# Hybrid block: state-space scan and top-k attention, gated, merged, normalised

A Trainium2 kernel in Tile, and a series of changes to it. Each change is traced through the code, then its result is given.

The kernel normalises 2048 tokens in 16 row tiles, splits values and weights into fp16 high and low parts, and projects them on TensorE into PSUM section by section. One branch runs a convolution and a chunked scan; the other picks at most 256 keys per row, writes masks to DRAM and runs attention in `att_A` and `att_B`. `att_B` feeds `pend`, and `pv` feeds `plo`; `pv` and `pv_lo` accumulate the value products in `po`, `pv_lo` divides and gates them, and `tail` scales and transposes the row for `fin_M`, whose result goes to `fin_O`. Generators interleave these streams in code order. The framework adds every semaphore, gives each tile its slot at its first write and releases it after all its accessors.

## The inputs

The reference program's inputs, by name, type and shape:

~~~text
x: float32 [1, 2048, 1024]
positions: int32 [1, 2048]
norm_w: float32 [1, 1024]
w_in: float32 [1, 1024, 6228]
gate_bias: float32 [1, 2048]
conv_w: float32 [1, 4, 1536]
conv_b: float32 [1, 1536]
dt_bias: float32 [1, 16]
a_log: float32 [1, 16]
d_skip: float32 [1, 16]
ssm_norm_w: float32 [1, 1024]
w_branch_a: float32 [1, 512, 1024]
w_branch_b: float32 [1, 1024, 1024]
w_out: float32 [1, 1024, 1024]
final_norm_w: float32 [1024]
~~~

## The kernel

This version passes the check below. Parts that the changes do not touch are left out, as marked.

~~~python
import math
from contextlib import ExitStack
import numpy as _np
import concourse.bass as bass
import concourse.tile as tile
from concourse import mybir
from concourse.masks import make_identity
FT = mybir.dt.float32
F16 = mybir.dt.float16
BF = mybir.dt.bfloat16
I32 = mybir.dt.int32
U8 = mybir.dt.uint8
I8 = mybir.dt.int8
AF = mybir.ActivationFunctionType
OP = mybir.AluOpType
AX = mybir.AxisListType
PSUM = bass.MemoryType.PSUM
DRAM = bass.MemoryType.DRAM
P = 128
S = 2048
D = 1024
NT = S // P
KC = D // P
H = 8
G = 2
HD = 64
IH = 4
NH = 16
SG = 4
TOPK = 256
EPS = 1e-6
C_Q, C_K, C_V, C_ZA, C_QI = 0, 512, 640, 768, 1280
C_ZB, C_XB, C_BB, C_CB, C_DT, C_GT = 1604, 2628, 3652, 3908, 4164, 4180
TINY = 2.0 ** -126
BIG = 3.0e38
def MARK(label):
    pass
def _chain(*gens):
    for g in gens:
        yield from g
def _run_all(gen):
    while True:
        try:
            next(gen)
        except StopIteration as e:
            return e.value
def _take(gen, n):
    for _ in range(n):
        try:
            yield next(gen)
        except StopIteration:
            return
# ... lines 53 to 95 left out
T_MIN = 14.0
SC15 = 16.0
NE = 6
TK = 380.0
NTK = 162
PRE = 4
MO = 4
ZM = 28
TLP = 0
XG = (0,), (1,), (2, 3)
SQE = "AVAA"
SPE = "PAAA"
TRE = "VA", "VA", "VA", "VA"
GB0 = 0
ORD = 'x0', 'p', 'b', 'x1', 'x2', 'x3', 'x'
EK = 4
PRE2 = 8
PNK = 3
PLD = 2
SQ0 = 5
PF0 = 6
NA = 2
LAG = 3
PB = 3
SPY = 2.0
QY = 0.3
PHA = 4
PL_ = 2
PQ_ = 2
PM = 0
XO = 0
PA_ = 6
A_F = 1.2
XT = 2.0, 8.0
DVE0 = 1000.0
T_OPS = 1.5
T_CNT = 4.5
F_FIN = 1.0
def hybrid_block(ctx, tc, a, out, dbg=None):
    nc = tc.nc
    V, A, PL, PE, SP = nc.vector, nc.scalar, nc.gpsimd, nc.tensor, nc.sync
    def pool(name, bufs, **kw):
        return ctx.enter_context(tc.tile_pool(name=name, bufs=bufs, **kw))
# ... lines 139 to 144 left out
    xp = xctx.enter_context(tc.tile_pool(name="xp", bufs=1))
    wpA = xctx.enter_context(tc.tile_pool(name="wpA", bufs=1))
    sctx = ExitStack()
    wsA = sctx.enter_context(tc.tile_pool(name="wsA", bufs=1))
    xsctx = ExitStack()
    xs = xsctx.enter_context(tc.tile_pool(name="xs", bufs=1))
    psc = ExitStack()
    psA = psc.enter_context(tc.tile_pool(name="psA", bufs=3, space=PSUM))
    psT = psc.enter_context(tc.tile_pool(name="psT", bufs=3, space=PSUM))
    psL = psc.enter_context(tc.tile_pool(name="psL", bufs=2, space=PSUM))
    def accps(shape, dt=FT):
        return psA.tile(shape, dt, name="acc", tag="acc")
    def trps(shape, dt=FT):
        return psT.tile(shape, dt, name="trp", tag="trp")
    def lgps0(shape, dt=FT):
        return psL.tile(shape, dt, name="lgp", tag="lgp")
    lgps = lgps0
    used = []
    wsc = cst.tile([P, 2 * 32], I32, name="wsc")
    wns = cst.tile([P, 32, KC], FT, name="wns")
    def pow2(f2, name):
        t = sm.tile([P, 1], I32, name=name + "t", tag="p2t")
# ... lines 167 to 177 left out
    def rsqrt(v, n, name, pool_):
        y = pool_.tile([P, n], FT, name=name + "y", tag="rsy")
        t = pool_.tile([P, n], FT, name=name + "t", tag="rst")
        yi = y.bitcast(I32)
        V.tensor_scalar(yi, v.bitcast(I32), 1, None, OP.logical_shift_right)
        V.tensor_scalar(yi, yi, -1.0, float(0x5F3759DF), OP.mult, OP.add)
        for _ in range(3):
            V.tensor_tensor(t, y, y, OP.mult)
            V.scalar_tensor_tensor(t, t, -0.5, v, OP.mult, OP.mult)
            V.scalar_tensor_tensor(y, t, 1.5, y, OP.add, OP.mult)
        return y
    def rsqrt_h(vh, name, pool_):
        y = pool_.tile([P, 1], FT, name=name + "y", tag="rsy")
        t = pool_.tile([P, 1], FT, name=name + "t", tag="rst")
        yi = y.bitcast(I32)
        V.tensor_scalar(yi, vh.bitcast(I32), 1, None, OP.logical_shift_right)
        V.tensor_scalar(yi, yi, -1.0, float(0x5F3759DF - 0x400000 - 2 ** 31), OP.mult, OP.add)
        for _ in range(3):
            V.tensor_scalar(t, y, y, vh, OP.mult, OP.mult)
            V.tensor_scalar(y, t, 1.5, y, OP.subtract, OP.mult)
        return y
    def weights_g(src, n, kc, name, stage, wp, wtag, junk=None):
        st = stage.tile([P, kc, n], FT, name=name + "w", tag="st")
        o = 0
        for sr in (src if isinstance(src, list) else [src]):
            SP.dma_start(st[:, :, o:o + sr.shape[1]], sr.rearrange("(c p) n -> p c n", p=P))
            o += sr.shape[1]
        yield 5.0
        if junk is None:
            hi = wp.tile([P, kc, n], F16, name=name + "hi", tag=wtag + "hi")
            lo = wp.tile([P, kc, n], F16, name=name + "lo", tag=wtag + "lo")
        ac = sm.tile([P, 1], FT, name=name + "a", tag="wac")
        A.activation(lo if junk is None else junk[0], st, AF.Square, accum_out=ac)
        yield 2.5
        if junk is not None:
            hi = wp.tile([P, kc, n], F16, name=name + "hi", tag=wtag + "hi")
            lo = wp.tile([P, kc, n], F16, name=name + "lo", tag=wtag + "lo")
        pf = trps([P, 1])
        PE.matmul(pf, mxn, ac, start=True, stop=True)
        f2 = sm.tile([P, 1], FT, name=name + "f", tag="wf2")
        V.tensor_copy(f2, pf)
        s, inv = pow2(f2, name)
        ns = wns[:, len(used) - 1, :kc]
        V.tensor_scalar(ns, nw, s, None, OP.mult)
        sc = [ns[:, c:c + 1] for c in range(kc)]
        for c in range(kc):
            PL.tensor_scalar(hi[:, c], st[:, c], sc[c], 0.0, OP.mult, OP.add)
            V.scalar_tensor_tensor(lo[:, c], st[:, c], sc[c], hi[:, c], OP.mult, OP.subtract)
            yield 0.45
        return hi, lo, s, inv
    def load_bc(pr2, ws):
        MARK("ssdW")
        w = yield from weights_g([w_d[:, C_BB + 128 * pr2:C_BB + 128 * pr2 + 128], w_d[:, C_CB + 128 * pr2:C_CB + 128 * pr2 + 128]],
                                 256, KC, f"bc{pr2}", ws, wpA, "w0")
        W["bc", pr2] = w[0], w[1], conv_scale(w[3], 8 + pr2, 2, 2, f"cwb{pr2}")
    def load_x(g, ws):
        MARK("ssdW")
        w = yield from weights_g(w_d[:, C_XB + 256 * g:C_XB + 256 * g + 256], 256, KC, f"x{g}", ws, (wpA, wpB)[g % 2], f"w{1 + 2 * (g % 2)}")
        W["x", g] = w[0], w[1], conv_scale(w[3], 2 * g, 2, 1, f"cwx{g}")
    W = {}
    ictx = ExitStack()
    wpB = ictx.enter_context(tc.tile_pool(name="wpB", bufs=1))
    sctx0 = ExitStack()
    p0 = sctx0.enter_context(tc.tile_pool(name="p0", bufs=4))
    wsS = sctx0.enter_context(tc.tile_pool(name="wsS", bufs=2))
    MARK("xT")
    xts = [p0.tile([P, D], FT, name="xt") for _ in range(4)]
    gb, gx = load_bc(0, wsS), load_x(0, wsS)
    par = xs.tile([P, P], FT, name="par")
    V.memset(par, 0.0)
    wrm = sm.tile([P, 1], FT, name="wrm")
# ... lines 249 to 256 left out
    id16 = cst.tile([P, P], F16, name="id16")
    make_identity(nc, id16)
    id32 = xs.tile([P, P], FT, name="id32")
    make_identity(nc, id32)
    ones = cst.tile([P, P], FT, name="ones")
    V.memset(ones, 1.0)
    triu = xs.tile([P, P], FT, name="triu")
    V.memset(triu, 1.0)
    PL.affine_select(triu, triu, pattern=[[1, P]], compare_op=OP.is_ge, fill=0.0, base=0, channel_multiplier=-1)
    parT = cst.tile([P, P], FT, name="parT")
    cw, cb_, nw, snw = parT[:, 0:48], parT[:, 48:60], parT[:, 60:68], parT[:, 68:76]
    sq16 = sm.tile([P, 16], FT, name="sq16")
    mx = cst.tile([P, 2], FT, name="mx")
    mxn = cst.tile([P, P], FT, name="mxn")
# ... lines 271 to 278 left out
    cs = xp.tile([P, NT, 16], FT, name="cs")
    sn = xp.tile([P, NT, 16], FT, name="sn")
    xh = xp.tile([P, KC, S], F16, name="xh")
    xl = xp.tile([P, KC, S], F16, name="xl")
# ... lines 283 to 311 left out
    def xstart():
        ss = [p0.tile([P, n], FT, name=f"ssb{k}") for k, n in enumerate(len(q) for q in XG)]
        th = [p0.tile([P, D], F16, name="th") for _ in range(4)]
        tl = [p0.tile([P, D], F16, name="tl") for _ in range(4)]
        def sq(k, o):
            if SQE[k] == "A":
                A.activation(th[k], xts[k], AF.Square, accum_out=o)
            else:
                V.tensor_tensor_reduce(th[k], xts[k], xts[k], 1.0, 0.0, OP.mult, OP.add, o)
# ... lines 321 to 338 left out
        for j, q in enumerate(XG):
            for n, k in enumerate(q):
                sq(k, ss[j][:, n:n + 1])
            one = 0.5 if len(q) == 1 else 1.0
            V.tensor_scalar(ss[j], ss[j], one * 2.0 ** -20 / D, one * EPS * 2.0 ** -20, OP.mult, OP.add)
            r = rsqrt_h(ss[j], f"xb{j}", p0) if len(q) == 1 else rsqrt(ss[j], len(q), f"xb{j}", p0)
            if j == 0:
                next(gb)
            if j == 1:
                next(gx)
            if j == 0 and GB0:
                _run_all(gb)
            for n, k in enumerate(q):
# ... lines 352 to 359 left out
    def xtile(i, p0):
        MARK("xT")
        xt = p0.tile([P, D], FT, name="xt")
        SP.dma_start(xt, x_d[i * P:(i + 1) * P])
        ss = p0.tile([P, 1], FT, name="ss")
        th = p0.tile([P, D], F16, name="th")
        tl = p0.tile([P, D], F16, name="tl")
        yield XT[0]
        MARK("xT")
        A.activation(th, xt, AF.Square, accum_out=ss)
        V.tensor_scalar(ss, ss, 2.0 ** -21 / D, EPS * 2.0 ** -21, OP.mult, OP.add)
        rs = rsqrt_h(ss, "xr", p0)
        A.activation(th, xt, AF.Copy, scale=rs)
        V.scalar_tensor_tensor(tl, xt, rs, th, OP.mult, OP.subtract)
        for src, dst in ((th, xh), (tl, xl)):
            SP.dma_start_transpose(dst[:, :, i * P:(i + 1) * P], src)
        yield XT[1]
    def proj(ps, i, hi, lo, first=True, last=True):
        tk = slice(i * P, (i + 1) * P)
        for c in range(KC):
            PE.matmul(ps, xh[:, c, tk], hi[:, c], start=(first and c == 0), stop=False)
            PE.matmul(ps, xh[:, c, tk], lo[:, c], start=False, stop=False)
            PE.matmul(ps, xl[:, c, tk], hi[:, c], start=False, stop=(last and c == KC - 1))
    def rope(t, nh, i, pool_, k=1):
        r1 = pool_.tile([P, k, nh, 16], FT, name="r1", tag=f"r1_{nh}", bufs=1)
        r2 = pool_.tile([P, k, nh, 16], FT, name="r2", tag=f"r2_{nh}", bufs=1)
# ... lines 386 to 390 left out
    dtb = xs.tile([P, NH], FT, name="dtb")
    SP.dma_start(dtb, a["dt_bias"].to_broadcast([P, NH]))
    nega = xs.tile([P, NH], FT, name="nega")
    SP.dma_start(nega, a["a_log"].to_broadcast([P, NH]))
    dsk = xs.tile([P, NH], FT, name="dsk")
# ... lines 396 to 399 left out
    dts = xs.tile([P, NT, NH], FT, name="dts")
    acm = xs.tile([P, NT, NH], FT, name="acm")
    fst = xs.tile([P, NT, NH], FT, name="fst")
    dec = xs.tile([P, NT, NH // 2], FT, name="dec")
    acr = dram.tile([NT * NH, P], FT, name="acr")
    ecr = dram.tile([NT * NH, P], FT, name="ecr")
    def dt_steps(b, pd):
# ... lines 407 to 410 left out
        N = 4 * NH
        bs = slice(4 * b, 4 * b + 4)
        fl = lambda t: t.rearrange("p i h -> p (i h)")
        raw = pd.tile([P, 4, NH], FT, name="dtraw")
# ... lines 415 to 420 left out
        e = pd.tile([P, N], FT, name="e")
        z = pd.tile([P, N], FT, name="z")
        q = pd.tile([P, N], FT, name="q")
# ... lines 424 to 435 left out
        da = pd.tile([P, 4, NH], FT, name="da")
# ... lines 437 to 455 left out
        ar = pd.tile([N, P], FT, name="ar")
        V.tensor_copy(ar, pr_[0:N])
        er = pd.tile([N, P], FT, name="er")
# ... lines 459 to 463 left out
    cbh = xs.tile([P, 12], FT, name="cbh")
    V.tensor_scalar(cbh, cb_, 0.5, None, OP.mult)
    hal = xs.tile([P, 12, 3], FT, name="hal")
    V.memset(hal, 0.0)
    obn = dram.tile([NT, P, 2, D], F16, name="obn")
    Sbd = [xs.tile([P, 2, P], FT, name=f"Sbd{k}") for k in range(2)]
    epsT = xs.tile([P, SG], FT, name="epsT")
    def conv(ps, m, cws, mi, cp, dst):
        rw = cp.tile([P, 515], FT, name="rw", tag="ct", bufs=3)
# ... lines 473 to 475 left out
        ac = cp.tile([P, 512], FT, name="cac", tag="cac")
# ... lines 477 to 479 left out
        th_ = cp.tile([P, 512], FT, name="cth", tag="ct", bufs=3)
# ... lines 481 to 490 left out
    def conv_scale(inv, m0, nm, step, name):
        cws = xs.tile([P, 4, nm], FT, name=name)
        V.tensor_scalar(cws, cw.rearrange("p (k m) -> p k m", k=4)[:, :, m0:m0 + (nm - 1) * step + 1:step], inv, 2.0 ** -11, OP.mult, OP.mult)
        return cws
    def load_z(g, ws):
        MARK("ssdW")
        w = yield from weights_g(w_d[:, C_ZB + 256 * g:C_ZB + 256 * g + 256], 256, KC, f"z{g}", ws, wpB, f"w{2 + 2 * (g % 2)}")
        hz = xs.tile([P, 1], FT, name=f"hz{g}")
# ... lines 499 to 501 left out
    X = {0}
    def load_i(c0, n, key, wp, tag, ws):
        MARK("ssdW")
        hi, lo, _, _ = yield from weights_g(w_d[:, c0:c0 + n], n, KC, key, ws, wp, tag)
        W[key] = hi, lo
    def load_dt(ws, wp):
        MARK("dt")
        hi, lo, _, inv = yield from weights_g(w_d[:, C_DT:C_DT + NH], NH, KC, "dt", ws, wp, "wd")
        idt = xs.tile([P, 1], FT, name="idt")
        V.tensor_scalar(idt, inv, 2.0 ** -10, None, OP.mult)
        W["dt"] = hi, lo, idt
    U = {}
    def projs(u):
# ... lines 515 to 517 left out
        if gl == 0:
            need(("bc", pr2))
            w = W["bc", pr2]
            BC = []
# ... lines 522 to 528 left out
            for m in range(2):
# ... lines 530 to 536 left out
                t = cp.tile([P, 512], FT, name=f"bct{m}", bufs=2) if m == 0 else cp.tile([P, 512], FT, name="bct1", tag="ct", bufs=3)
# ... lines 538 to 541 left out
            dd = bcp.tile([P, 2, 512], FT, name="dd")
# ... lines 543 to 548 left out
            bb = bcp.tile([P, 4, 2, 2, HD], FT, name="bb")
# ... lines 550 to 554 left out
        xT = xzp.tile([P, 2, 512], FT, name="xT")
# ... lines 556 to 561 left out
        zu = xzp.tile([P, 4, 256], FT, name="zu")
# ... lines 563 to 565 left out
        for k in range(0, 4, 2):
# ... lines 567 to 573 left out
            zt = sp.tile([P, 2, 256], FT, name="zt", bufs=1)
# ... lines 575 to 578 left out
    LD = {}
    TAIL = []
    def scan_load(u, k):
        MARK("ssd")
        c, g = 4 * (u // 2 % 4) + k, 2 * (u // 8) + u % 2
        bc = sp.tile([P, 4, P], FT, name="bc")
        SP.dma_start(bc, acr[16 * c + 4 * g:16 * c + 4 * g + 4].partition_broadcast(P))
        e0 = sp.tile([P, 2, P], FT, name="e0")
# ... lines 587 to 590 left out
    def scan(u):
# ... lines 592 to 598 left out
        ssq = sp.tile([P, 4], FT, name="ssq")
        hs = slice(4 * g, 4 * g + 4)
        gp = slice(gl * HD, (gl + 1) * HD)
        D_ = {}
        def stage_a(k):
# ... lines 604 to 615 left out
            xk = sp.tile([P, 4, HD], FT, name="xk")
            A.copy(xk, px.rearrange("p j (r d) -> p (j r) d", r=2))
            xd = sp.tile([P, 4, HD], FT, name="xd")
            V.tensor_tensor(xd, px.rearrange("p j (r d) -> p (j r) d", r=2), bc4(dts[:, c, hs]), OP.mult)
            cm = sp.tile([P, P], FT, name="cm")
# ... lines 621 to 623 left out
            xdd = sp.tile([P, 4, HD], FT, name="xdd")
# ... lines 625 to 627 left out
        def stage_c(k):
# ... lines 629 to 631 left out
            py = psL.tile([P, 2, P], FT, name="lgp", tag="lgp")
# ... lines 633 to 648 left out
            sj = sp.tile([P, 256], BF, name="sj", bufs=1)
            A.activation(sj, zu[:, k], AF.Square, accum_out=ssq[:, k:k + 1])
        def tail():
            MARK("ssdT")
            vv = sp.tile([P, 4], FT, name="vv")
            V.tensor_scalar(vv, ssq, 2.0 ** -30, epsT[:, g:g + 1], OP.mult, OP.add)
            rs = rsqrt(vv, 4, "sr", sp)
            yield 0.5
            for k in range(4):
                MARK("ssdT")
                hl = sp.tile([P, 2, 256], F16, name="ohl")
                A.activation(hl[:, 0], zu[:, k], AF.Copy, scale=rs[:, k:k + 1])
                V.scalar_tensor_tensor(hl[:, 1], zu[:, k], rs[:, k:k + 1], hl[:, 0], OP.mult, OP.subtract)
                SP.dma_start(obn[4 * b + k, :, :, 256 * g:256 * g + 256], hl)
                yield 0.5
# ... lines 664 to 692 left out
    def need(key):
        while key not in W:
            next(wst[0], None)
    NI = IH * HD + HD + IH
    hix = dram.tile([NT, P, 6 * P], F16, name="hix")
    wix = cst.tile([P, NT, IH], FT, name="wix")
    kk = None
    def idx_tiles(i0, i1, p1):
        for i in range(i0, i1):
            MARK("idx")
            ps = accps([P, NI])
            proj(ps[:, 0:256], i, *W["iq"])
            proj(ps[:, 256:NI], i, *W["ik"])
            t = p1.tile([P, 5, HD], FT, name="it")
            A.activation(t, ps[:, 0:320].rearrange("p (h d) -> p h d", d=HD), AF.Copy, scale=2.0 ** -15)
            A.activation(wix[:, i], ps[:, 320:324], AF.Copy, scale=2.0 ** -63)
            rope(t[:, None], 5, i, p1)
            hl = p1.tile([P, 6, 2, HD], F16, name="hl")
            V.tensor_copy(hl[:, 0:4, 0], t[:, 0:4])
            V.tensor_tensor(hl[:, 0:4, 1], t[:, 0:4], hl[:, 0:4, 0], OP.subtract)
            kk_ = t[:, 4:5].to_broadcast([P, 2, HD])
            V.tensor_copy(hl[:, 4], kk_)
            V.tensor_tensor(hl[:, 5], kk_, hl[:, 4], OP.subtract)
            SP.dma_start(hix[i], hl.rearrange("p j a d -> p (j a d)"))
            if i >= NE:
                load_k(i)
            yield 3.4
    def load_k(i):
        SP.dma_start_transpose(kk[:, :, i * P:(i + 1) * P], hix[i, :, IH * P:])
    def scan_last():
        yield from scan(15)
        yield from TAIL.pop(0)
# ... lines 725 to 730 left out
    if True:
        ra_ = dict(reuse_waits="tile")
        actx, cctx, ectx = ExitStack(), ExitStack(), ExitStack()
        sp = actx.enter_context(tc.tile_pool(name="sp", bufs=2, **ra_))
        xzp = actx.enter_context(tc.tile_pool(name="xzp", bufs=2, **ra_))
        bcp = actx.enter_context(tc.tile_pool(name="bcp", bufs=2, **ra_))
        cp = cctx.enter_context(tc.tile_pool(name="cp", bufs=2, **ra_))
        p0b = ectx.enter_context(tc.tile_pool(name="p0b", bufs=1, **ra_))
        pd = ectx.enter_context(tc.tile_pool(name="pd", bufs=1, **ra_))
        if True:
# ... lines 741 to 750 left out
            for u in range(-1, 15):
# ... lines 752 to 761 left out
                if u == 9:
                    rope_tables(p0b.tile([P, D], FT, name="xt"))
# ... lines 764 to 770 left out
                if u == 14:
# ... lines 772 to 778 left out
                    p1 = actx.enter_context(tc.tile_pool(name="p1a", bufs=2, **ra_))
# ... lines 780 to 784 left out
    psA = psc.enter_context(tc.tile_pool(name="psA1", bufs=PA_, space=PSUM, reuse_waits="tile"))
    psT = psc.enter_context(tc.tile_pool(name="psT1", bufs=8 - PA_, space=PSUM, reuse_waits="tile"))
# ... lines 787 to 789 left out
    lnb = kv.tile([P, 1], FT, name="lnb")
    V.memset(lnb, 8 * math.log(2.0))
    q2t = [kv.tile([P, H, P], F16, name="q2t")]
# ... lines 793 to 795 left out
    kx = kctx.enter_context(tc.tile_pool(name="kx", bufs=1, side="right", reuse_waits="tile"))
    p1 = ictx.enter_context(tc.tile_pool(name="p1", bufs=2, reuse_waits="tile"))
    kk = kx.tile([P, 2, S], F16, name="kk")
    jkS = [kx.tile([P, KC, 256], I8, name="jkS")]
# ... lines 800 to 803 left out
    jkV = junkp.tile([P, S], U8, name="jkV")
    jkA = jkS[0].rearrange("p k n -> p (k n)")
    msk = dram.tile([NT, P, S], BF, name="msk")
    tie = junkp.tile([P, S], FT, name="tie")
    PL.iota(tie, pattern=[[1, S]], base=1, channel_multiplier=0, allow_small_or_imprecise_dtypes=True)
    V.tensor_scalar(tie, tie, -TINY, None, OP.mult)
    cbias = cst.tile([P, P], FT, name="cbias")
    V.memset(cbias, 0.0)
    PL.affine_select(cbias, cbias, pattern=[[-1, P]], compare_op=OP.is_ge, fill=-BIG, base=0, channel_multiplier=1)
    cmask = cst.tile([P, P], BF, name="cmask")
    V.memset(cmask, 0.0)
    PL.affine_select(cmask, cmask, pattern=[[-1, P]], compare_op=OP.is_ge, fill=-(2.0 ** 60), base=0, channel_multiplier=1)
    idb = cst.tile([P, P], BF, name="idb")
    V.tensor_copy(idb, id16)
    cmaskT = cst.tile([P, 1, P], BF, name="cmaskT")
    V.memset(cmaskT, 0.0)
    PL.affine_select(cmaskT[:, 0], cmaskT[:, 0], pattern=[[1, P]], compare_op=OP.is_ge, fill=-(2.0 ** 60), base=0, channel_multiplier=-1)
    ysc = junkp.tile([P, S], FT, name="ysc")
    kz = cst.tile([P, 4, NT], FT, name="kz")
    SP.dma_start(kz, a["rank"])
    cneg = cst.tile([P, 1], FT, name="cneg")
    V.memset(cneg, -(2.0 ** 60))
    nsel = cst.tile([P, NT], FT, name="nsel")
    V.memset(nsel, 0.0)
    bad = cst.tile([P, 1], I32, name="bad")
    qts = {}
    def load_q(i, lp):
        if i not in qts:
            qts[i] = lp.tile([P, IH, P], F16, name="qs", tag="qs")
            SP.dma_start_transpose(qts[i], hix[i, :, 0:IH * P])
        return qts[i]
    def scores(i, sc, lp, s1):
# ... lines 836 to 839 left out
        for c0 in range(0, n, 512):
            c1 = min(n, c0 + 512)
            for h in range(IH):
# ... lines 843 to 845 left out
                r = lp.tile([P, 512], FT, name="r", tag="r")
# ... lines 847 to 851 left out
    def causal(i, sc):
        n = (i + 1) * P
        V.tensor_tensor(sc[:, n - P:n], sc[:, n - P:n], cbias, OP.add)
    NPASS = "PNM" + 10 * "L"
    nrm = cst.tile([P, 3], FT, name="nrm")
    od = dram.tile([P, 2, KC, D], F16, name="od")
    inv_o = []
    def early_weights():
        def load(src, j):
            kc = src.shape[0] // P
            st = pre.tile([P, KC, P], FT, name="pst", tag="pst")
            SP.dma_start(st[:, :kc], src[:, j * P:(j + 1) * P].rearrange("(c p) n -> p c n", p=P))
            return st[:, :kc]
        for k, nm in enumerate(("w_branch_a", "w_branch_b", "w_out")):
            src = a[nm][0]
            acs = sm.tile([P, 8], FT, name=nm + "q", tag="wacq")
# ... lines 868 to 874 left out
            ac = sm.tile([P, 1], FT, name=nm + "c", tag="wac")
# ... lines 876 to 885 left out
        for j in range(8):
# ... lines 887 to 889 left out
            hl = pre.tile([P, 2, KC, P], F16, name="phl", tag="phl")
# ... lines 891 to 896 left out
    def topk_group(tiles, scp, lp):
        ng = len(tiles)
        def st(name, w=1, dt=FT, **kw):
            return lp.tile([P, w, ng], dt, name=name, tag=name, **kw)
        sct = {}
        s1 = lp.tile([P, ng, 4], FT, name="s1", tag="s1")
        s2 = st("s2")
        V.memset(s1, 0.0)
        sca = scp.tile([P, 46 * P], FT, name="sca", tag="sca")
# ... lines 906 to 936 left out
        SS, XX = st("SS", 6), st("XX", 6)
# ... lines 938 to 948 left out
        def bc_(t, k):
            return t.to_broadcast([P, k, ng])
        MMp = None
        cnt, t1, t2, hf = st("cnt"), st("t1"), st("t2"), st("hf", 2)
        for ps_ in NPASS:
# ... lines 954 to 979 left out
            MM = st("MM", 6, I32)
# ... lines 981 to 986 left out
        cand = lp.tile([P, ng, 9], FT, name="cand", tag="cand")
# ... lines 988 to 996 left out
        oh = lp.tile([P, ng, 9], FT, name="oh", tag="oh")
# ... lines 998 to 1003 left out
        for k, i in enumerate(tiles):
            n = (i + 1) * P
            mk = ysc.bitcast(BF)[:, k % 3 * S:(k % 3 + 1) * S] if k % 3 < 2 else lp.tile([P, S], BF, name="mk", tag="mk", bufs=1)
# ... lines 1007 to 1011 left out
    def topk_stream():
        for lo_, hi_ in ((2, 9), (9, 13), (13, 16)):
            yield from topk_group(list(range(lo_, hi_)), scp, lp)
            yield 8.0
    MARK("sect")
    qd = dram.tile([NT, P, H * HD], FT, name="qd")
    zd = dram.tile([NT, P, H * HD], FT, name="zd")
    gd = dram.tile([NT, P, 2 * D], FT, name="gd")
    KK = kv.tile([P, G, 2, S], F16, name="KK")
    KHt, K2t = ([KK[:, g, j] for g in range(G)] for j in range(2))
    Vt = kv.tile([P, NT, G, 130], F16, name="Vt")
    V.memset(Vt, 1.0)
    nsec = []
    GTB = [3]
    def sect(c0, n, name):
        nsec.append(name)
        return weights_g(w_d[:, c0:c0 + n], n, KC, name, wsA, wpA, f"w{1 - len(nsec) % 2}", jkS)
    class gates:
        def __init__(self, k):
            self.k = k
        def prep(self):
            k = self.k
            self.hi, self.lo, _, inv_g = yield from sect(C_GT + 256 * k, 256, f"gt{k}")
            self.gi = cst.tile([P, 1], FT, name=f"gi{k}")
            V.tensor_scalar(self.gi, inv_g, 2.0 ** -10, None, OP.mult)
            self.gb = (kv if k == 7 else ev).tile([P, 256], FT, name="gb", tag=f"gb{k // 7}")
            SP.dma_start(self.gb, a["gate_bias"][:, 256 * k:256 * k + 256].to_broadcast([P, 256]))
        def tile(self, i, ps):
            k = self.k
            t = ev.tile([P, 2, 256], FT, name="gt", bufs=GTB[0])
            V.scalar_tensor_tensor(t, ps, self.gi, self.gb[:, None, :].to_broadcast([P, 2, 256]), OP.mult, OP.add)
            A.activation(t, t, AF.Tanh, scale=0.5)
            SP.dma_start(gd[i:i + 2, :, 256 * k:256 * k + 256].rearrange("i p n -> p i n"), t)
    class silu_a:
        def __init__(self, k):
            self.k = k
        def prep(self):
            k = self.k
            self.hi, self.lo, _, inv = yield from sect(C_ZA + 256 * k, 256, f"za{k}")
            self.z = cst.tile([P, 1], FT, name=f"zi{k}")
            V.tensor_scalar(self.z, inv, 2.0 ** -11, None, OP.mult)
        def tile(self, i, ps):
            k = self.k
            t = ev.tile([P, 2, 256], FT, name="zt2", tag="gt", bufs=GTB[0])
            A.activation(t, ps, AF.Tanh, scale=self.z)
            V.scalar_tensor_tensor(t, t, 1.0, ps, OP.add, OP.mult)
            SP.dma_start(zd[i:i + 2, :, 256 * k:256 * k + 256].rearrange("i p n -> p i n"), t)
    class keys:
        def prep(self):
            self.hi, self.lo, _, self.inv = yield from sect(C_K, 256, "kv")
        def tile(self, i, ps):
            t = ev.tile([P, 2, 4, HD], FT, name="kvt", tag="gt", bufs=GTB[0])
            A.activation(t, ps.rearrange("p i (h d) -> p i h d", d=HD), AF.Copy, scale=2.0 ** -15)
            rope(t[:, :, 0:2], 2, i, ev, 2)
            ks = ev.tile([P, 2, G, 2, P], F16, name="kst", tag="gt", bufs=GTB[0])
            PL.memset(ks[:, :, :, 1, 66:128], 0.0)
            PL.memset(ks[:, :, :, 1, 64:66], 2.0 ** 15)
            for hf in range(2):
                V.tensor_copy(ks[:, :, :, 0, hf * 64:hf * 64 + 64], t[:, :, 0:2])
            V.tensor_tensor(ks[:, :, :, 1, 0:64], t[:, :, 0:2], ks[:, :, :, 0, 0:64], OP.subtract)
            V.tensor_copy(Vt[:, i:i + 2, :, 0:64], t[:, :, 2:4])
            V.tensor_tensor(Vt[:, i:i + 2, :, 65:129], t[:, :, 2:4], Vt[:, i:i + 2, :, 0:64], OP.subtract)
            for k in range(2):
                SP.dma_start_transpose(KK[:, :, :, (i + k) * P:(i + k + 1) * P].rearrange("p g j t -> p (g j) t"),
                                       ks[:, k].rearrange("p g j n -> p (g j n)"))
    class queries:
        def __init__(self, k):
            self.k = k
        def prep(self):
            k = self.k
            self.hi, self.lo, _, self.inv = yield from sect(C_Q + 256 * k, 256, f"q{k}")
        def tile(self, i, ps):
            k = self.k
            t = ev.tile([P, 2, 4, HD], FT, name="qt2", tag="gt", bufs=GTB[0])
            A.activation(t, ps.rearrange("p i (h d) -> p i h d", d=HD), AF.Copy, scale=2.0 ** -15)
            rope(t, 4, i, ev, 2)
            SP.dma_start(qd[i:i + 2, :, 256 * k:256 * k + 256].rearrange("i p n -> p i n"), t.rearrange("p i h d -> p i (h d)"))
    def project(secs, preps):
        for _ in preps[0]:
            pass
        for k, sec in enumerate(secs):
            nxt = preps[k + 1] if k + 1 < len(secs) else iter(())
            for i in range(0, NT, 2):
                MARK("sect")
                ps = accps([P, 2, 256])
                for h in range(2):
                    proj(ps[:, h], i + h, sec.hi, sec.lo, h == 0, h == 1)
                    if h == 1:
                        sec.tile(i, ps)
                    if i + h in ((SQ0, *range(PF0, PF0 + 10)) if k == 0 else range(10)):
                        next(nxt, None)
                    if i + h in ((13, 15) if k == 0 else (9, 13)) and k + 2 < len(secs):
                        next(preps[k + 2])
                    yield 2.6
    qsc = [cst.tile([P, 1], FT, name=f"qsc{k}") for k in range(2)]
    kvs = keys()
    qs_ = [queries(k) for k in range(2)]
    zas = [silu_a(k) for k in range(2)]
    secs = qs_ + [kvs] + zas + [gates(k) for k in range(8)]
    preps = [sec.prep() for sec in secs]
    for i, _ in enumerate(idx_tiles(NE, NT, p1)):
        for _ in range((1, 0, 1, 0, 2, 2, 2, 2, 0, 0)[i]):
# ... lines 1114 to 1118 left out
    ev = sctx.enter_context(tc.tile_pool(name="ev", bufs=1, reuse_waits="tile"))
    pre = kctx.enter_context(tc.tile_pool(name="pre", bufs=1, side="right"))
    scp = kctx.enter_context(tc.tile_pool(name="scp", bufs=1, side="right"))
    lp = kctx.enter_context(tc.tile_pool(name="lp", bufs=2, side="right"))
# ... lines 1123 to 1126 left out
    ra = cst.tile([P, 1], FT, name="ra")
    io = cst.tile([P, 1], FT, name="io")
    kctx.close()
    wb = pool("wb", 1, side="right", reuse_waits="tile")
    wpa = [wb.tile([P, 4, D], F16, name=f"wpa{k}") for k in range(2)]
    wpb = [wb.tile([P, KC, D], F16, name=f"wpb{k}") for k in range(2)]
    def late_weights():
        fa = sm.tile([P, 1], FT, name="fa")
# ... lines 1135 to 1146 left out
        def load(src, kc, ns, dst, q):
            st = wsF.tile([P, kc, 256], FT, name="wl", tag="st")
            SP.dma_start(st, src[:, 256 * q:256 * q + 256].rearrange("(c p) n -> p c n", p=P))
            return st
        sts = [load(*jobs[0]), load(*jobs[1])]
        for k, (_, kc, ns, dst, q) in enumerate(jobs):
            st, cs_ = sts.pop(0), slice(256 * q, 256 * q + 256)
            if k == PNK:
                ne = sm.tile([P, NT], FT, name="ne")
                V.tensor_tensor(ne, nsel, kz[:, 3], OP.not_equal)
                nb = sm.tile([P, 1], FT, name="nb")
# ... lines 1158 to 1167 left out
    with tc.tile_pool(name="wsF", bufs=2, side="right", reuse_waits="tile") as wsF:
        jkS[0] = wsF.tile([P, KC, 256], I8, name="jkS2", bufs=1)
# ... lines 1170 to 1176 left out
    psQ = pool("psQ", PQ_, space=PSUM, reuse_waits="tile") if PQ_ else psL
    psO = pool("psO", 2, space=PSUM, reuse_waits="tile")
    psA = psc.enter_context(tc.tile_pool(name="psS", bufs=6 - PL_ - PQ_, space=PSUM, reuse_waits="tile"))
    fi = at = pw = None
    lag = 1
    def lgps2(shape, dt=FT):
        return psL.tile(shape, dt, name="lg2", tag="lg2")
    def fips(shape):
        return psF.tile(shape, FT, name="fi2", tag="fi2")
    def rowscale(f2, name, pool_):
        t = pool_.tile([P, 1], I32, name=name + "t", tag="rs1")
        s = pool_.tile([P, 1], I32, name=name + "s", tag=name + "s")
        v = pool_.tile([P, 1], I32, name=name + "v", tag=name + "v")
        V.tensor_scalar(t, f2.bitcast(I32), 1, 0x3F800000, OP.logical_shift_right, OP.bitwise_and)
        V.tensor_scalar(s, t, -1.0, 204.0 * 2 ** 23, OP.mult, OP.add)
        V.tensor_scalar(v, t, 50.0 * 2 ** 23, None, OP.add)
        return s.bitcast(FT), v.bitcast(FT)
    def split_T(src, s, t, dst, nb, pe=False):
        A.activation(t[:, 0], src, AF.Copy, scale=s)
        n = nb * P // (2 if nb == KC else 1)
        for c in range(0, nb * P, n):
            V.scalar_tensor_tensor(t[:, 1, c:c + n], src[:, c:c + n], s, t[:, 0, c:c + n], OP.mult, OP.subtract)
        yield SPY
        if not pe:
            SP.dma_start_transpose(dst.rearrange("p a k t -> p (a k) t"), t.rearrange("p a n -> p (a n)"))
            return
        m = KC // nb
        for hl in range(0, 2, m):
            pp = lgps2([P, m, nb, P], F16)
            for a in range(m):
                for k in range(nb):
                    PE.transpose(pp[:, a, k], t[:, hl + a, k * P:(k + 1) * P], id16)
            A.copy(dst[:, hl:hl + m], pp)
            yield KC * 0.056
    NQ = 3
    st_, oTs, mts = {}, {}, {}
    def load_mt(i):
        mts[i] = at.tile([P, NT, P], BF, name="mkt")
        SP.dma_start_transpose(mts[i][:, 0:i + 1], msk[i, :, 0:(i + 1) * P])
    def att_A(i):
# ... lines 1217 to 1219 left out
        q32 = at.tile([P, H, HD], FT, name="q32")
        SP.dma_start(q32.rearrange("p h d -> p (h d)"), qd[i])
        mk = None
        if i >= 2:
            mk = at.tile([P, n if lag == 1 else S], BF, name="mka", bufs=1)
# ... lines 1225 to 1229 left out
        q1 = at.tile([P, H, 2, HD], F16, name="q1", bufs=1)
# ... lines 1231 to 1236 left out
        Q1 = ac.tile([P, H, P], F16, name="Q1", bufs=2)
        SP.dma_start_transpose(Q1, q1.rearrange("p h a d -> p (h a d)"))
        yield QY
        mxs_ = at.tile([P, H, 4], FT, name="mxs")
        for h in range(H):
            for c in range(nck):
                MARK("attA")
                c0, c1 = c * 512, min(n, c * 512 + 512)
                ps = psQ.tile([P, 512], FT, name="lq", tag="lq" if PQ_ else "lg2")
                PE.matmul(ps[:, :c1 - c0], Q1[:, h], KHt[h // 4][:, c0:c1], start=True, stop=True)
                jk = pw.tile([P, 512], BF, name="jk", tag="jk", bufs=1)
# ... lines 1248 to 1255 left out
        rm = at.tile([P, H], FT, name="rm")
# ... lines 1257 to 1262 left out
        Q2 = ac.tile([P, H, P], F16, name="Q2", bufs=2)
        SP.dma_start_transpose(Q2, q2.rearrange("p h n -> p (h n)"))
        st_[i] = (Q1, Q2)
        yield 0.5
    pend, plo, tails = [], [], []
    def pv():
        MARK("attB")
        if len(plo) >= (PLD if lag > 1 else 1):
            pv_lo()
        i, g, j, ph, pl, B = pend.pop(0)
        if j == 0:
            B["po"] = psO.tile([P, 4, 128], FT, name="po", tag="po")
        for h in range(4):
            PE.matmul(B["po"][:, h, 0:65], ph[:, h], Vt[:, j, g, 0:65], start=(j == 0 and h == 0), stop=False)
            PE.matmul(B["po"][:, h, 0:64], ph[:, h], Vt[:, j, g, 65:129], start=False, stop=False)
        plo.append((i, g, j, pl, B))
        while j == i and plo:
            pv_lo()
    def pv_lo():
        i, g, j, pl, B = plo.pop(0)
        po, oa = B["po"], B["oa"]
        for h in range(4):
            PE.matmul(po[:, h, 0:65], pl[:, h], Vt[:, j, g, 0:65], start=False, stop=(j == i and h == 3))
        if j == i:
            rc = at.tile([P, 4], FT, name="rc")
            oag = oa[:, 4 * g:4 * g + 4]
            V.reciprocal(rc, po[:, :, 64])
            V.tensor_tensor(oag, po[:, :, 0:64], rc[:, :, None].to_broadcast([P, 4, HD]), OP.mult)
            PL.tensor_tensor(oag, oag, B["za"][:, 4 * g:4 * g + 4], OP.mult)
            if g == G - 1:
                tails.append(tail(i, B))
    def tail(i, B):
        MARK("attB")
        oaf = B["oa"].rearrange("p h d -> p (h d)")
        t = at.tile([P, 2, H * HD], F16, name="spa", bufs=1)
        f2 = at.tile([P, 1], FT, name="f2a")
        A.activation(t[:, 1].bitcast(BF), oaf, AF.Square, accum_out=f2)
        s_a, v_a = rowscale(f2, "ra", at)
        va = ac.tile([P, 1], FT, name="va", bufs=NQ)
        V.tensor_tensor(va, v_a, ra, OP.mult)
        oT = ac.tile([P, 2, 4, P], F16, name="oT", bufs=NQ)
        yield
        yield from split_T(oaf, s_a, t, oT, 4, i == NT - 1)
        oTs[i] = (oT, va)
    def flush():
        while pend:
            pv()
        while tails:
            _run_all(tails.pop(0))
    def att_B(i):
        Q1, Q2 = st_.pop(i)
        mt = mts.pop(i, None)
        MARK("attB")
        B = {"za": at.tile([P, H, HD], FT, name="za"), "oa": at.tile([P, H, HD], FT, name="oa", bufs=1)}
        SP.dma_start(B["za"].rearrange("p h d -> p (h d)"), zd[i])
        for g in range(G):
            for j in range(i + 1):
# ... lines 1320 to 1327 left out
                p32 = pw.tile([P, 4, P], FT, name="p32", bufs=PB if lag > 1 else 2)
# ... lines 1329 to 1335 left out
                ph = pw.tile([P, 4, P], F16, name="ph", bufs=lag + 1 if lag > 1 else 2)
                pl = pw.tile([P, 4, P], F16, name="pl", bufs=lag + 1 + PLD if lag > 1 else 3)
                if j % 4 < PHA:
                    A.copy(ph, p32)
                else:
                    PL.tensor_scalar(ph, p32, 1.0, 0.0, OP.mult, OP.add)
                PL.tensor_tensor(pl, p32, ph, OP.subtract)
                pend.append((i, g, j, ph, pl, B))
                if len(pend) > lag:
                    pv()
                if tails and next(tails[0], True) is True:
                    tails.pop(0)
                yield 1.0
    def fin_M(i, fi):
        rows = slice(i * P, (i + 1) * P)
        oT, f1 = oTs.pop(i)
        MARK("finM")
        obt = fi.tile([P, 2, KC, P], F16, name="obt", bufs=1)
        SP.dma_start_transpose(obt.rearrange("p a k t -> p (a k) t"), obn[i].rearrange("t a d -> t (a d)"))
        mg = fi.tile([P, D], FT, name="mg", bufs=1)
        f2 = fi.tile([P, 2], FT, name="f2m")
        t = fi.tile([P, 2, D], F16, name="spm", bufs=1)
        for nh in range(2):
            cs_ = slice(512 * nh, 512 * nh + 512)
            gt = fi.tile([P, 2, 512], FT, name="gtl")
            SP.dma_start(gt, gd[i].rearrange("p (b n) -> p b n", b=2)[:, :, 512 * nh:512 * nh + 512])
            pa = fips([P, 512])
            for k in range(4):
                MARK("finM")
                PE.matmul(pa, oT[:, 0, k], wpa[0][:, k, cs_], start=(k == 0), stop=False)
                PE.matmul(pa, oT[:, 0, k], wpa[1][:, k, cs_], start=False, stop=False)
                PE.matmul(pa, oT[:, 1, k], wpa[0][:, k, cs_], start=False, stop=(k == 3))
                yield 0.64
            pb = fips([P, 512])
            for k in range(KC):
                MARK("finM")
                PE.matmul(pb, obt[:, 0, k], wpb[0][:, k, cs_], start=(k == 0), stop=False)
                PE.matmul(pb, obt[:, 0, k], wpb[1][:, k, cs_], start=False, stop=False)
                PE.matmul(pb, obt[:, 1, k], wpb[0][:, k, cs_], start=False, stop=(k == KC - 1))
                yield 0.64
            MARK("finM")
            V.scalar_tensor_tensor(gt[:, 0], gt[:, 0], 1.0, pa, OP.add, OP.mult)
            V.scalar_tensor_tensor(gt[:, 1], gt[:, 1], 1.0, pb, OP.add, OP.mult)
            V.scalar_tensor_tensor(mg[:, cs_], gt[:, 0], f1, gt[:, 1], OP.mult, OP.add)
            A.activation(t[:, 1, cs_].bitcast(BF), mg[:, cs_], AF.Square, accum_out=f2[:, nh:nh + 1])
        V.tensor_tensor(f2[:, 0:1], f2[:, 0:1], f2[:, 1:2], OP.add)
        s_m, v_m = rowscale(f2[:, 0:1], "rm", fi)
        fo = fi.tile([P, 1], FT, name="fo")
        V.tensor_tensor(fo, v_m, io, OP.mult)
        mT = fi.tile([P, 2, KC, P], F16, name="mT", bufs=1)
        yield from split_T(mg, s_m, t, mT, KC, i == NT - 1)
        st_[-1 - i] = (mT, fo)
    def fin_O(i, fi):
        rows = slice(i * P, (i + 1) * P)
        mT, fo = st_.pop(-1 - i)
        MARK("finO")
        xr = [fi.tile([P, 512], FT, name="xr", bufs=3) for _ in range(2)]
        for nh in range(2):
            SP.dma_start(xr[nh], x_d[rows, 512 * nh:512 * nh + 512])
        s1 = fi.tile([P, 2], FT, name="s1")
        sq = fi.tile([P, 512], BF, name="sq", bufs=1)
        for nh in range(2):
            cs_ = slice(512 * nh, 512 * nh + 512)
            pq = fips([P, 512])
            for k in range(KC):
                MARK("finO")
                PE.matmul(pq, mT[:, 0, k], wout[0][:, k, cs_], start=(k == 0), stop=False)
                PE.matmul(pq, mT[:, 0, k], wout[1][:, k, cs_], start=False, stop=False)
                PE.matmul(pq, mT[:, 1, k], wout[0][:, k, cs_], start=False, stop=(k == KC - 1))
                yield 0.64
            MARK("finO")
            V.scalar_tensor_tensor(xr[nh], pq, fo, xr[nh], OP.mult, OP.add)
            A.activation(sq, xr[nh], AF.Square, accum_out=s1[:, nh:nh + 1])
        V.tensor_scalar(s1[:, 0:1], s1[:, 0:1], s1[:, 1:2], None, OP.add)
        V.tensor_scalar(s1[:, 0:1], s1[:, 0:1], 0.5 / D, 0.5 * EPS, OP.mult, OP.add)
        rs = rsqrt_h(s1[:, 0:1], "fr", fi)
        for nh in range(2):
            cs_ = slice(512 * nh, 512 * nh + 512)
            V.scalar_tensor_tensor(xr[nh], xr[nh], rs, fnw[:, cs_], OP.mult, OP.mult)
            SP.dma_start(out[rows, cs_], xr[nh])
        yield 0.1
    tA = lambda i: 2.0 + QY + 8 * (i + 1) * P / 2400
    tB = lambda i: 2.0 * (i + 1)
    T_FIN = 12 * 2 * 0.64 + 8 * 2 * 0.64 + 1.4
    def load_out():
        for c in range(KC):
            for k in range(2):
                SP.dma_start(wout[k][:, c], od[:, k, c])
                yield
        SP.dma_start(fnw, a["final_norm_w"].rearrange("(o d) -> o d", o=1).to_broadcast([P, D]))
    def last(i):
        if i == NT - 1:
            flush()
        return
        yield
# ... lines 1431 to 1459 left out
    with tc.tile_pool(name="ev2", bufs=1, reuse_waits="tile") as ev, tc.tile_pool(name="at0", bufs=1, reuse_waits="tile") as at, \
            tc.tile_pool(name="pw0", bufs=2, reuse_waits="tile") as pw:
# ... lines 1462 to 1470 left out
    wout = [wf.tile([P, KC, D], F16, name=f"wo{k}") for k in range(2)]
    fnw = wf.tile([P, D], FT, name="fnw")
    def attention(first):
        nonlocal fi, at, pw, lag
        lag = LAG
        with tc.tile_pool(name="fi", bufs=2, reuse_waits="tile") as fi, tc.tile_pool(name="at", bufs=2, reuse_waits="tile") as at, \
                tc.tile_pool(name="pw", bufs=3, reuse_waits="tile") as pw:
# ... lines 1478 to 1493 left out
    def exact_topk(gp):
        nonlocal kk, tie, lgps
        lgps = lgps2
        kk = gp.tile([P, 2, S], F16, name="kk2", bufs=1)
        tie = gp.tile([P, S], FT, name="tie2", bufs=1)
# ... lines 1499 to 1502 left out
        left = gp.tile([P, S], FT, name="left", bufs=1)
        PL.iota(left, pattern=[[-1, S]], base=S, channel_multiplier=0, allow_small_or_imprecise_dtypes=True)
        qts.clear()
        for i in range(2, NT):
            n = (i + 1) * P
            x = gp.tile([P, S], FT, name="xsc", tag="xsc", bufs=1)
            y = gp.tile([P, S], FT, name="ysc2", tag="ysc2", bufs=1)
            jk = gp.tile([P, S], U8, name="jk2", tag="jk2", bufs=1)
            s1 = gp.tile([P, 4], FT, name="s12", tag="s12")
            _run_all(scores(i, x, gp, s1))
            causal(i, x)
            u, m, cand, thr, ge = (gp.tile([P, 1], I32, name=nm, tag=nm) for nm in ("u", "m", "cand", "thr", "ge"))
            cnt, nd, t = (gp.tile([P, 1], FT, name=nm, tag=nm) for nm in ("cnt2", "nd", "t2_"))
# ... lines 1516 to 1528 left out
            T = thr.bitcast(FT)
# ... lines 1530 to 1539 left out
            mk = gp.tile([P, S], BF, name="mk2", tag="mk2", bufs=1)
            V.scalar_tensor_tensor(mk[:, :n], x[:, :n], T, y[:, :n], OP.is_le, OP.mult)
            SP.dma_start(msk[i, :, :n], mk[:, :n])
    with tc.If(nc.values_load(bad[0:1, 0:1], min_val=0, max_val=1) > 0):
        with tc.tile_pool(name="gp", bufs=2) as gp:
# ... lines 1545 to 1556 left out
CONSTS = {"rank": _rank}
_INS = ["x", "positions", "norm_w", "w_in", "gate_bias", "conv_w", "conv_b", "dt_bias", "a_log", "d_skip",
        "ssm_norm_w", "w_branch_a", "w_branch_b", "w_out", "final_norm_w"]
def kernel(**inputs):
# ... lines 1561 to 1564 left out
    for name in _INS:
        v = _np.ascontiguousarray(inputs[name])
        arrays["in_" + name] = v
        aps[name] = nc.dram_tensor("in_" + name, v.shape, mybir.dt.from_np(v.dtype), kind="ExternalInput").ap()
    for name, f in CONSTS.items():
        v = f()
        arrays["in_" + name] = v
        aps[name] = nc.dram_tensor("in_" + name, v.shape, FT, kind="ExternalInput").ap()
    o = nc.dram_tensor("out_x", (S, D), FT, kind="ExternalOutput").ap()
    with tile.TileContext(nc, schedule_with_timeline_sim=True) as tc:
        with ExitStack() as ctx:
            hybrid_block(ctx, tc, aps, o)
    r = _run(nc, [arrays], core_ids=[0])
    return r.results[0]["out_x"].reshape(1, S, D)
~~~

## The check

Each version is built for the chip and then run in the instruction-level simulator with its race detector on. The run must end, and the outputs must be finite and agree with the reference within bounds. A version can fail by a data race (a PSUM bank conflict among them), a semaphore race, a deadlock, NaN or inf, wrong values, a read of memory that it has not written, or a refusal by the build. The simulator fills memory that was never written with NaN and refuses most reads of bytes that still belong to an earlier tile. Tile gives a tile its slot at its first write; tiles of one tag take their slots in the order in which the code first writes them, while other ready work may be reordered; a deadlock over slots is found when the kernel is built.

## Change 1, to the kernel above

~~~diff
--- before.py
+++ after.py
@@ -1271,10 +1271,9 @@
             pv_lo()
         i, g, j, ph, pl, B = pend.pop(0)
         if j == 0:
-            B["po"] = psO.tile([P, 4, 128], FT, name="po", tag="po")
+            B["po"] = [psO.tile([P, 2, 256], FT, name="po", tag="po") for _ in range(2)]
         for h in range(4):
-            PE.matmul(B["po"][:, h, 0:65], ph[:, h], Vt[:, j, g, 0:65], start=(j == 0 and h == 0), stop=False)
-            PE.matmul(B["po"][:, h, 0:64], ph[:, h], Vt[:, j, g, 65:129], start=False, stop=False)
+            PE.matmul(B["po"][h // 2][:, h % 2, 0:129], ph[:, h], Vt[:, j, g, 0:129], start=(j == 0 and h % 2 == 0), stop=False)
         plo.append((i, g, j, pl, B))
         while j == i and plo:
             pv_lo()
@@ -1282,18 +1281,28 @@
         i, g, j, pl, B = plo.pop(0)
         po, oa = B["po"], B["oa"]
         for h in range(4):
-            PE.matmul(po[:, h, 0:65], pl[:, h], Vt[:, j, g, 0:65], start=False, stop=(j == i and h == 3))
+            PE.matmul(po[h // 2][:, h % 2, 0:65], pl[:, h], Vt[:, j, g, 0:65], start=False, stop=(j == i and h % 2 == 1))
         if j == i:
             rc = at.tile([P, 4], FT, name="rc")
-            oag = oa[:, 4 * g:4 * g + 4]
-            V.reciprocal(rc, po[:, :, 64])
-            V.tensor_tensor(oag, po[:, :, 0:64], rc[:, :, None].to_broadcast([P, 4, HD]), OP.mult)
-            PL.tensor_tensor(oag, oag, B["za"][:, 4 * g:4 * g + 4], OP.mult)
+            for b in range(2):
+                pob = po[b]
+                oag = oa[:, 4 * g + 2 * b:4 * g + 2 * b + 2]
+                rcb = rc[:, 2 * b:2 * b + 2]
+                V.reciprocal(rcb, pob[:, :, 64])
+                if XO == 2:
+                    for h in range(2):
+                        A.activation(oag[:, h], pob[:, h, 0:64], AF.Copy, scale=rcb[:, h:h + 1])
+                        V.scalar_tensor_tensor(oag[:, h], pob[:, h, 65:129], rcb[:, h:h + 1], oag[:, h], OP.mult, OP.add)
+                else:
+                    V.tensor_copy(oag, pob[:, :, 0:64])
+                    V.tensor_tensor(oag, oag, pob[:, :, 65:129], OP.add)
+                    (V if XO else PL).tensor_tensor(oag, oag, rcb[:, :, None].to_broadcast([P, 2, HD]), OP.mult)
             if g == G - 1:
                 tails.append(tail(i, B))
     def tail(i, B):
         MARK("attB")
         oaf = B["oa"].rearrange("p h d -> p (h d)")
+        V.tensor_tensor(oaf, oaf, B["za"].rearrange("p h d -> p (h d)"), OP.mult)
         t = at.tile([P, 2, H * HD], F16, name="spa", bufs=1)
         f2 = at.tile([P, 1], FT, name="f2a")
         A.activation(t[:, 1].bitcast(BF), oaf, AF.Square, accum_out=f2)
@@ -1571,7 +1580,7 @@
         arrays["in_" + name] = v
         aps[name] = nc.dram_tensor("in_" + name, v.shape, FT, kind="ExternalInput").ap()
     o = nc.dram_tensor("out_x", (S, D), FT, kind="ExternalOutput").ap()
-    with tile.TileContext(nc, schedule_with_timeline_sim=True) as tc:
+    with tile.TileContext(nc) as tc:
         with ExitStack() as ctx:
             hybrid_block(ctx, tc, aps, o)
     r = _run(nc, [arrays], core_ids=[0])
~~~

The change splits each `po` accumulator into two `[P, 2, 256]` PSUM tiles with one 129-column matmul per head, moves the `za` product into `tail`, and drops `schedule_with_timeline_sim=True`. Two things are to be checked: whether both `psO` slots are released before the next group's first write under the resulting schedule, and whether each `start` flag clears only sums that are no longer needed.

`pool("psO", 2, ...)` has two slots, and a `[P, 2, 256]` tile of `FT` fills 2 × 256 × 4 = 2048 bytes, one bank. Head 0 first writes `po[0]` and head 2 first writes `po[1]`, so a group takes both slots. Their last readers are `V.reciprocal`, `V.tensor_copy` and the add of columns 65:129; the multiply by `rcb` touches SBUF only. `while j == i and plo:` emits them inside the `pv()` call with `j == i`, ahead of the next group's `j == 0`. They wait for their own matmuls, `rc` and `oa`, never for the next group's sums, so both slots come free under any schedule.

`start` is true at `j == 0` for heads 0 and 2, once per bank. The Trainium skill's page "PSUM — Partial Sum Buffer" says that such a matmul clears the written-bits of its whole bank. Heads 1 and 3 follow at columns 256:385 and overwrite; the bank's older sums were read before the slot passed on. Columns 0:64 and 65:129 are added, and `rcb` and `za` each multiply once.

Verdict: it passes the check.

Result: the version passed the check.

## Change 2, on top of change 1

~~~diff
--- before.py
+++ after.py
@@ -186,16 +186,6 @@
             V.scalar_tensor_tensor(t, t, -0.5, v, OP.mult, OP.mult)
             V.scalar_tensor_tensor(y, t, 1.5, y, OP.add, OP.mult)
         return y
-    def rsqrt_h(vh, name, pool_):
-        y = pool_.tile([P, 1], FT, name=name + "y", tag="rsy")
-        t = pool_.tile([P, 1], FT, name=name + "t", tag="rst")
-        yi = y.bitcast(I32)
-        V.tensor_scalar(yi, vh.bitcast(I32), 1, None, OP.logical_shift_right)
-        V.tensor_scalar(yi, yi, -1.0, float(0x5F3759DF - 0x400000 - 2 ** 31), OP.mult, OP.add)
-        for _ in range(3):
-            V.tensor_scalar(t, y, y, vh, OP.mult, OP.mult)
-            V.tensor_scalar(y, t, 1.5, y, OP.subtract, OP.mult)
-        return y
     def weights_g(src, n, kc, name, stage, wp, wtag, junk=None):
         st = stage.tile([P, kc, n], FT, name=name + "w", tag="st")
         o = 0
@@ -339,9 +329,8 @@
         for j, q in enumerate(XG):
             for n, k in enumerate(q):
                 sq(k, ss[j][:, n:n + 1])
-            one = 0.5 if len(q) == 1 else 1.0
-            V.tensor_scalar(ss[j], ss[j], one * 2.0 ** -20 / D, one * EPS * 2.0 ** -20, OP.mult, OP.add)
-            r = rsqrt_h(ss[j], f"xb{j}", p0) if len(q) == 1 else rsqrt(ss[j], len(q), f"xb{j}", p0)
+            V.tensor_scalar(ss[j], ss[j], 2.0 ** -20 / D, EPS * 2.0 ** -20, OP.mult, OP.add)
+            r = rsqrt(ss[j], len(q), f"xb{j}", p0)
             if j == 0:
                 next(gb)
             if j == 1:
@@ -367,8 +356,8 @@
         yield XT[0]
         MARK("xT")
         A.activation(th, xt, AF.Square, accum_out=ss)
-        V.tensor_scalar(ss, ss, 2.0 ** -21 / D, EPS * 2.0 ** -21, OP.mult, OP.add)
-        rs = rsqrt_h(ss, "xr", p0)
+        V.tensor_scalar(ss, ss, 2.0 ** -20 / D, EPS * 2.0 ** -20, OP.mult, OP.add)
+        rs = rsqrt(ss, 1, "xr", p0)
         A.activation(th, xt, AF.Copy, scale=rs)
         V.scalar_tensor_tensor(tl, xt, rs, th, OP.mult, OP.subtract)
         for src, dst in ((th, xh), (tl, xl)):
@@ -1107,7 +1096,7 @@
     kvs = keys()
     qs_ = [queries(k) for k in range(2)]
     zas = [silu_a(k) for k in range(2)]
-    secs = qs_ + [kvs] + zas + [gates(k) for k in range(8)]
+    secs = [gates(k) for k in range(7)] + zas + qs_ + [kvs, gates(7)]
     preps = [sec.prep() for sec in secs]
     for i, _ in enumerate(idx_tiles(NE, NT, p1)):
         for _ in range((1, 0, 1, 0, 2, 2, 2, 2, 0, 0)[i]):
@@ -1187,9 +1176,11 @@
         t = pool_.tile([P, 1], I32, name=name + "t", tag="rs1")
         s = pool_.tile([P, 1], I32, name=name + "s", tag=name + "s")
         v = pool_.tile([P, 1], I32, name=name + "v", tag=name + "v")
-        V.tensor_scalar(t, f2.bitcast(I32), 1, 0x3F800000, OP.logical_shift_right, OP.bitwise_and)
-        V.tensor_scalar(s, t, -1.0, 204.0 * 2 ** 23, OP.mult, OP.add)
-        V.tensor_scalar(v, t, 50.0 * 2 ** 23, None, OP.add)
+        V.tensor_scalar(t, f2.bitcast(I32), 24, None, OP.logical_shift_right)
+        V.tensor_scalar(s, t, -1.0, 204.0, OP.mult, OP.add)
+        V.tensor_scalar(s, s, 23, None, OP.logical_shift_left)
+        V.tensor_scalar(v, t, 50.0, None, OP.add)
+        V.tensor_scalar(v, v, 23, None, OP.logical_shift_left)
         return s.bitcast(FT), v.bitcast(FT)
     def split_T(src, s, t, dst, nb, pe=False):
         A.activation(t[:, 0], src, AF.Copy, scale=s)
@@ -1308,7 +1299,7 @@
         A.activation(t[:, 1].bitcast(BF), oaf, AF.Square, accum_out=f2)
         s_a, v_a = rowscale(f2, "ra", at)
         va = ac.tile([P, 1], FT, name="va", bufs=NQ)
-        V.tensor_tensor(va, v_a, ra, OP.mult)
+        V.tensor_copy(va, v_a)
         oT = ac.tile([P, 2, 4, P], F16, name="oT", bufs=NQ)
         yield
         yield from split_T(oaf, s_a, t, oT, 4, i == NT - 1)
@@ -1357,7 +1348,7 @@
                 yield 1.0
     def fin_M(i, fi):
         rows = slice(i * P, (i + 1) * P)
-        oT, f1 = oTs.pop(i)
+        oT, v_a = oTs.pop(i)
         MARK("finM")
         obt = fi.tile([P, 2, KC, P], F16, name="obt", bufs=1)
         SP.dma_start_transpose(obt.rearrange("p a k t -> p (a k) t"), obn[i].rearrange("t a d -> t (a d)"))
@@ -1383,20 +1374,20 @@
                 PE.matmul(pb, obt[:, 1, k], wpb[0][:, k, cs_], start=False, stop=(k == KC - 1))
                 yield 0.64
             MARK("finM")
+            f1 = fi.tile([P, 1], FT, name="f1")
+            V.tensor_tensor(f1, v_a, ra, OP.mult)
             V.scalar_tensor_tensor(gt[:, 0], gt[:, 0], 1.0, pa, OP.add, OP.mult)
             V.scalar_tensor_tensor(gt[:, 1], gt[:, 1], 1.0, pb, OP.add, OP.mult)
             V.scalar_tensor_tensor(mg[:, cs_], gt[:, 0], f1, gt[:, 1], OP.mult, OP.add)
             A.activation(t[:, 1, cs_].bitcast(BF), mg[:, cs_], AF.Square, accum_out=f2[:, nh:nh + 1])
         V.tensor_tensor(f2[:, 0:1], f2[:, 0:1], f2[:, 1:2], OP.add)
         s_m, v_m = rowscale(f2[:, 0:1], "rm", fi)
-        fo = fi.tile([P, 1], FT, name="fo")
-        V.tensor_tensor(fo, v_m, io, OP.mult)
         mT = fi.tile([P, 2, KC, P], F16, name="mT", bufs=1)
         yield from split_T(mg, s_m, t, mT, KC, i == NT - 1)
-        st_[-1 - i] = (mT, fo)
+        st_[-1 - i] = (mT, v_m)
     def fin_O(i, fi):
         rows = slice(i * P, (i + 1) * P)
-        mT, fo = st_.pop(-1 - i)
+        mT, v_m = st_.pop(-1 - i)
         MARK("finO")
         xr = [fi.tile([P, 512], FT, name="xr", bufs=3) for _ in range(2)]
         for nh in range(2):
@@ -1413,11 +1404,13 @@
                 PE.matmul(pq, mT[:, 1, k], wout[0][:, k, cs_], start=False, stop=(k == KC - 1))
                 yield 0.64
             MARK("finO")
-            V.scalar_tensor_tensor(xr[nh], pq, fo, xr[nh], OP.mult, OP.add)
+            f2 = fi.tile([P, 1], FT, name="f2")
+            V.tensor_tensor(f2, v_m, io, OP.mult)
+            V.scalar_tensor_tensor(xr[nh], pq, f2, xr[nh], OP.mult, OP.add)
             A.activation(sq, xr[nh], AF.Square, accum_out=s1[:, nh:nh + 1])
         V.tensor_scalar(s1[:, 0:1], s1[:, 0:1], s1[:, 1:2], None, OP.add)
-        V.tensor_scalar(s1[:, 0:1], s1[:, 0:1], 0.5 / D, 0.5 * EPS, OP.mult, OP.add)
-        rs = rsqrt_h(s1[:, 0:1], "fr", fi)
+        V.tensor_scalar(s1[:, 0:1], s1[:, 0:1], 1.0 / D, EPS, OP.mult, OP.add)
+        rs = rsqrt(s1[:, 0:1], 1, "fr", fi)
         for nh in range(2):
             cs_ = slice(512 * nh, 512 * nh + 512)
             V.scalar_tensor_tensor(xr[nh], xr[nh], rs, fnw[:, cs_], OP.mult, OP.mult)
~~~

The change replaces `rsqrt_h` by `rsqrt`, reorders `secs`, rewrites `rowscale` with shifts by 24 and 23, and moves the `ra` and `io` products into `fin_M` and `fin_O`. Two things are to be checked: whether the `gb0` and `gt` slots can be handed on in the new section order, and whether `ra` and `io` each enter the result exactly once.

The `gb` tiles of `gates(0)` to `gates(6)` share the single slot of `gb0`; `gates(7)` uses `gb1` in `kv`. A `prep` ends on its eleventh advance. `preps[1]` gets that one at `i + h == 14`, ahead of `sec.tile` for `i` = 14. In sections 1 to 5, `preps[k + 1]` ends at `i + h == 8`, while tiles 8 to 14 still read the old bias. That DMA waits for the read of tile 14, which needs no new bias. In the first pool `ev`, `gt` has three slots of 2 KiB, of which `keys.tile` holds two; the stores that free them are ready work and may pass the waiting DMA. No circle closes.

`va` is a plain copy of `v_a`, and `fin_M` multiplies it by `ra` into `f1`, used in one term of `mg`. `st_` carries `v_m`, and `fin_O` multiplies it by `io` into `f2`, which scales `pq`. Each factor enters once. In `rowscale`, `204.0` minus `t` and `50.0` plus `t`, shifted by 23, are exponent fields that sum to 254, so `s` times `v` is 1. Every `rsqrt` that replaces an `rsqrt_h` gets the full mean square.

Verdict: it passes the check.

Result: the version passed the check.

## Change 3, on top of change 2

~~~diff
--- before.py
+++ after.py
@@ -1096,7 +1096,7 @@
     kvs = keys()
     qs_ = [queries(k) for k in range(2)]
     zas = [silu_a(k) for k in range(2)]
-    secs = [gates(k) for k in range(7)] + zas + qs_ + [kvs, gates(7)]
+    secs = qs_ + [kvs] + zas + [gates(k) for k in range(8)]
     preps = [sec.prep() for sec in secs]
     for i, _ in enumerate(idx_tiles(NE, NT, p1)):
         for _ in range((1, 0, 1, 0, 2, 2, 2, 2, 0, 0)[i]):
~~~

The change puts `secs` in the order `qs_`, `kvs`, `zas` and then all eight `gates` sections. Two things are to be checked: whether the `gb0`, `gt` and weight slots can be handed from section to section in this order without a cycle of waits, and whether `gd` is fully written before `fin_M` loads `gt` from it.

`sect` alternates the tags `w0` and `w1`. `hi` and `lo` of section k + 2 are first written on the third advance of its `prep`, at `i + h == 0` of section k + 1, when all 16 row tiles of section k have been emitted. `gates(0)`, at index 5, is the first holder of `gb0`. `gates(1)` to `gates(6)` emit their bias DMA at `i + h == 8` of the preceding `gates` section; it waits for that section's read at `i` = 14, which needs no new bias. `gates(7)` uses `gb1`. In the first pool `ev`, `gt` has three slots; `keys.tile` holds two, `kvt` and `kst`, and stores or reads free them. No wait points back.

Eight `gates` sections times eight row pairs make 64 stores, covering 16 row tiles × 2048 columns of `gd`. Each tile step takes `gt` from `ev`, and the last pool of that name is `ev2`, whose `with` ends ahead of `attention`. `fi` is `None` until `attention` opens it. The loads in `fin_M` are thus emitted after the stores, and access tracking on `gd` makes each load wait for them.

Verdict: it passes the check.

Result: the version passed the check.

## Change 4, on top of change 2

~~~diff
--- before.py
+++ after.py
@@ -1293,13 +1293,12 @@
     def tail(i, B):
         MARK("attB")
         oaf = B["oa"].rearrange("p h d -> p (h d)")
-        V.tensor_tensor(oaf, oaf, B["za"].rearrange("p h d -> p (h d)"), OP.mult)
         t = at.tile([P, 2, H * HD], F16, name="spa", bufs=1)
         f2 = at.tile([P, 1], FT, name="f2a")
         A.activation(t[:, 1].bitcast(BF), oaf, AF.Square, accum_out=f2)
         s_a, v_a = rowscale(f2, "ra", at)
         va = ac.tile([P, 1], FT, name="va", bufs=NQ)
-        V.tensor_copy(va, v_a)
+        V.tensor_tensor(va, v_a, ra, OP.mult)
         oT = ac.tile([P, 2, 4, P], F16, name="oT", bufs=NQ)
         yield
         yield from split_T(oaf, s_a, t, oT, 4, i == NT - 1)
~~~

The change removes the multiply of `oaf` by `B["za"]` from `tail` and fills `va` with the product of `v_a` and `ra` in place of a copy. Two things are to be checked: whether `ra` enters `f1` exactly once between `tail` and `fin_M`, and whether `oaf` carries the factor `za` exactly once when it is squared and split.

`tail` now fills `va` by `V.tensor_tensor(va, v_a, ra, OP.mult)` and stores `oTs[i] = (oT, va)`. `fin_M` unpacks that tile under the name `v_a` and runs `V.tensor_tensor(f1, v_a, ra, OP.mult)`. So `f1` holds `ra` twice.

In `pv_lo` of the version it starts from, `oag` gets the copy of columns 0:64, the add of 65:129 and, with `XO = 0`, the Pool multiply by `rcb`. None of these reads `za`. The line removed from `tail` was the only reader of `B["za"]`, which `att_B` still loads from `zd[i]`. All 512 columns of `oaf` therefore carry `za` zero times when they are squared and split.

The missing gate is met first: it alters `oaf` ahead of `rowscale`, while the doubled `ra` enters only at `va`. `s_a` times `v_a` is 1 and acts per row, so neither it nor `ra` can supply an elementwise `za`. `pa` is formed from ungated attention, `mg` takes it with the wrong factor, and `out_x` is wrong in the attention branch.

Verdict: it gives wrong values.

Result: the version gave wrong values.

~~~text
output 0 (1, 2048, 1024): relative error 8.452e-02 (under 2e-2 is asked for); farthest at (0, 541, 179): 9.420899391174316 for 21.32582664489746
~~~
